# A change to a kernel

A Trainium2 kernel in Tile. Each change is traced through the code before it is run; then its result is given, and at the end why.

## The inputs

From the reference program:

~~~python
D_MODEL = 1024
BATCH = 1
SEQ = 1024
DEPTH = 2
N_A_LAYERS = DEPTH // 2
N_B_LAYERS = DEPTH - N_A_LAYERS
CHUNK = 128
A_WIDTH = 2 * D_MODEL
A_GROUPS = 8
A_GROUP_CH = A_WIDTH // A_GROUPS
HEAD_DIM = 64
N_Q_HEADS = D_MODEL // HEAD_DIM
N_KV_HEADS = 4
Q_PER_KV = N_Q_HEADS // N_KV_HEADS
B_WIDTH = N_Q_HEADS * HEAD_DIM
KV_WIDTH = N_KV_HEADS * HEAD_DIM
WINDOW = 128
BLOCK = 128
EPS = 1e-6
kernel_name = "yoco_gmlp_swa_sink_hybrid"
_drawn_inputs = setup_inputs
def setup_inputs(seed: int = 0) -> dict:
    key = jax.random.key(seed)
    ks = jax.random.split(key, 20)
    f32 = jnp.float32
    nrm = lambda k, shape, scale: jax.random.normal(k, shape, f32) * scale
    x = jax.random.normal(ks[0], (BATCH, SEQ, D_MODEL), f32)
    a_w_in = nrm(ks[1], (N_A_LAYERS, D_MODEL, 3 * A_WIDTH), D_MODEL ** -0.5)
    a_ln_g = 1.0 + nrm(ks[2], (N_A_LAYERS, A_WIDTH), 0.05)
    a_ln_b = nrm(ks[3], (N_A_LAYERS, A_WIDTH), 0.02)
    a_w_s = nrm(ks[4], (N_A_LAYERS, A_GROUPS, CHUNK, CHUNK), CHUNK ** -0.5)
    a_b_s = 1.0 + nrm(ks[5], (N_A_LAYERS, A_GROUPS, CHUNK), 0.1)
    a_w_out = nrm(ks[6], (N_A_LAYERS, A_WIDTH, D_MODEL), A_WIDTH ** -0.5)
    a_pre_g = 1.0 + nrm(ks[7], (N_A_LAYERS, D_MODEL), 0.05)
    a_post_g = 1.0 + nrm(ks[8], (N_A_LAYERS, D_MODEL), 0.05)
    kv_norm_g = 1.0 + nrm(ks[9], (D_MODEL,), 0.05)
    w_k = nrm(ks[10], (D_MODEL, KV_WIDTH), D_MODEL ** -0.5)
    w_v = nrm(ks[11], (D_MODEL, KV_WIDTH), D_MODEL ** -0.5)
    b_w_in = nrm(ks[12], (N_B_LAYERS, D_MODEL, 2 * B_WIDTH), D_MODEL ** -0.5)
    b_sinks = nrm(ks[13], (N_B_LAYERS, N_Q_HEADS), 0.5)
    b_w_out = nrm(ks[14], (N_B_LAYERS, B_WIDTH, D_MODEL), B_WIDTH ** -0.5)
    b_pre_g = 1.0 + nrm(ks[15], (N_B_LAYERS, D_MODEL), 0.05)
    b_post_g = 1.0 + nrm(ks[16], (N_B_LAYERS, D_MODEL), 0.05)
    return {"x": x, "a_w_in": a_w_in, "a_ln_g": a_ln_g, "a_ln_b": a_ln_b, "a_w_s": a_w_s,
            "a_b_s": a_b_s, "a_w_out": a_w_out, "a_pre_g": a_pre_g, "a_post_g": a_post_g,
            "kv_norm_g": kv_norm_g, "w_k": w_k, "w_v": w_v, "b_w_in": b_w_in, "b_sinks": b_sinks,
            "b_w_out": b_w_out, "b_pre_g": b_pre_g, "b_post_g": b_post_g}
def setup_inputs(seed=0):
    import zlib
    import numpy as np
    out = dict(_drawn_inputs(seed))
    spreads = {}
    factors = {'a_ln_b': 5.672}
    for name, (base, spread) in spreads.items():
        noise = np.random.default_rng([zlib.crc32(name.encode()), seed]).standard_normal(out[name].shape)
        drawn = base * np.exp(spread * noise) if base else spread * noise
        out[name] = __import__('jax').numpy.asarray(drawn.astype(out[name].dtype))
    for name, factor in factors.items():
        out[name] = (out[name] * factor).astype(out[name].dtype)
    return out
~~~

## The kernel

This version passes the check below. Parts that the changes do not touch are left out, as marked.

~~~python
from contextlib import ExitStack
import concourse.bass as bass
import concourse.tile as tile
from concourse import mybir
from concourse._compat import with_exitstack
F32 = mybir.dt.float32
F32R = mybir.dt.float32r
BF16 = mybir.dt.bfloat16
U32 = mybir.dt.uint32
AF = mybir.ActivationFunctionType
ALU = mybir.AluOpType
P = 128
D = 1024
S = 1024
TH = 512
NH = S // TH
KT = D // P
AW = 2048
CT = AW // P
G = 8
NB = S // P
EPS = 1e-6
G_PRE, G_LNG, G_LNB, G_KV, G_BPRE = 0, 8, 24, 40, 48
N_GAIN = 56
C_ID, C_BIAS, C_MERGE, C_PREV, C_QS = 0, 128, 640, 768, 896
N_CONST = 898
def step(*gens):
    for g in gens:
        next(g, None)
def chain(*gens):
    for g in gens:
        yield from g
def drain(g):
    for _ in g:
        pass
@with_exitstack
def tile_yoco(
    ctx: ExitStack,
    tc: tile.TileContext,
    x: bass.AP,
    xT: bass.AP,
# ... lines 42 to 52 left out
    sinks: bass.AP,
    consts: bass.AP,
    out: bass.AP,
):
    nc = tc.nc
    PS = bass.MemoryType.PSUM
    big = ctx.enter_context(tc.tile_pool(name="big", bufs=1))
    const = ctx.enter_context(tc.tile_pool(name="const", bufs=1))
    wpool = ctx.enter_context(tc.tile_pool(name="wpool", bufs=2))
    st = ctx.enter_context(tc.tile_pool(name="st", bufs=2))
    psum = ctx.enter_context(tc.tile_pool(name="psum", bufs=4, space=PS))
    dram = ctx.enter_context(tc.tile_pool(name="dram", bufs=1, space=bass.MemoryType.DRAM))
    def bank(tag, name):
        return psum.tile([P, 512], F32, tag=tag, name=name)
    h1d = [[dram.tile([P, D], F32, name=f"h1d{h}_{t}") for t in range(4)] for h in range(NH)]
    gn = const.tile([P, N_GAIN], F32, name="gn")
    nc.scalar.dma_start(out=gn, in_=gains)
    ident = const.tile([P, P], F32, name="ident")
    ones = const.tile([P, P], F32, name="ones")
    nc.vector.memset(ones, 1.0)
    small = const.tile([P, 5], F32, name="small")
# ... lines 74 to 76 left out
    def raw_tile(name):
        return wpool.tile([P, 1024], F32, tag="raw", name=f"raw_{name}", bufs=3)
    def wload(src, name):
        raw = raw_tile(name)
        nc.sync.dma_start(out=raw, in_=src)
        return raw
    def split(hi, lo, src):
        nc.scalar.activation(hi, src, AF.Copy)
        nc.vector.tensor_tensor(lo, src, hi.bitcast(F32), ALU.subtract)
    def split_scaled(hi, lo, src, g):
        nc.scalar.activation(hi, src, AF.Copy, scale=g)
        nc.vector.scalar_tensor_tensor(lo, src, g, hi.bitcast(F32), ALU.mult, ALU.subtract)
    class Weights:
        def __init__(self):
            self.order = []
            q, z = ([(wqz[i, m], "q") for m in range(8)] for i in range(2))
            kv = [(wkv[kp], f"kv{kp}") for kp in range(4)]
            self.order += q + kv + z + kv + q + z
            self.order += [(wo_b[gd, cp], "") for gd in range(2) for cp in range(4)]
            self.raw, self.done, self.at = [], [], 0
        def load(self, i):
            while len(self.raw) <= min(i, len(self.order) - 1):
                n = len(self.raw)
                src, kind = self.order[n]
                self.raw.append(wload(src, f"w{n}"))
        def split(self, i):
            while len(self.done) <= min(i, len(self.order) - 1):
                n = len(self.done)
                self.load(n)
                raw, kind = self.raw[n], self.order[n][1]
                hi = wpool.tile([P, 1024], F32R, tag="whi", name=f"whi{n}")
                lo = wpool.tile([P, 1024], F32R, tag="wlo", name=f"wlo{n}")
                halves = [slice(kk * 512, kk * 512 + 512) for kk in range(2)]
                if kind == "q":
                    rv = raw.rearrange("p (k c) -> p k c", k=KT)
                    g = gn[:, G_BPRE:G_BPRE + KT].unsqueeze(2).broadcast_to([P, KT, P])
                    nc.gpsimd.tensor_tensor(rv, rv, g, ALU.mult)
                if kind[:2] == "kv":
                    for kk, cs in enumerate(halves):
                        split_scaled(hi[:, cs], lo[:, cs], raw[:, cs], gain(G_KV, 2 * int(kind[2:]) + kk))
                else:
                    split(hi, lo, raw)
                self.done.append((hi, lo))
        def get(self):
            self.split(self.at)
            self.at += 1
            return self.done[self.at - 1]
        def ahead(self):
            self.split(self.at)
            self.load(self.at + 1)
    def gain(c, k):
        return gn[:, c + k:c + k + 1]
    weights = Weights()
    def wnext():
        w = weights.get()
        weights.ahead()
        return w
    def mm3(out, a_hi, a_lo, b_hi, b_lo, start, stop):
        nc.tensor.matmul(out, lhsT=a_hi, rhs=b_hi, start=start, stop=False, skip_group_check=True)
        nc.tensor.matmul(out, lhsT=a_hi, rhs=b_lo, start=False, stop=False, skip_group_check=True)
        nc.tensor.matmul(out, lhsT=a_lo, rhs=b_hi, start=False, stop=stop, skip_group_check=True)
    def pair(tag, name):
        return (big.tile([P, KT, TH], F32R, tag=tag + "a", name=name + "_hi"),
                big.tile([P, KT, TH], F32R, tag=tag + "b", name=name + "_lo"))
    def rstd(dst, ss, name, n=4):
        nc.vector.tensor_scalar(dst, ss, 1.0 / D, EPS, ALU.mult, ALU.add)
        nc.gpsimd.tensor_tensor(dst, dst, nhalf[:, :n], ALU.pow)
    def sumsq(acc, src, name):
        j = st.tile([P, src.shape[-1]], BF16, tag="junk", name=f"junk_{name}", bufs=1)
        nc.scalar.activation(j, src, AF.Square, accum_out=acc)
    def load_tok(src, name):
        t = st.tile([P, D], F32, tag="xt", name=name)
        nc.sync.dma_start(out=t, in_=src)
        return t
    def xrow(h, t):
        return x[h * TH + t * P:h * TH + (t + 1) * P, :]
    HT = KT // 2
    def add(out, a, b, op, eng=None):
        (eng or nc.vector).tensor_tensor(out, a, b, op)
    def copy(out, a):
        nc.scalar.activation(out, a, AF.Copy)
    def xrow(h, t):
        return x[h * TH + t * P:h * TH + (t + 1) * P, :]
    class Ring:
        def __init__(self, *places):
            self.places, self.at = places, 0
        def take(self, name):
            self.at += 1
            return self.places[(self.at - 1) % len(self.places)](name)
    def raw_of(pool, tag, bufs):
        return lambda name: pool.tile([P, 1024], F32, tag=tag, name=f"{tag}_{name}", bufs=bufs)
    def pair_of(pool, t, bufs):
        return lambda name: [pool.tile([P, 1024], F32R, tag=t + e, name=f"{t}{e}_{name}", bufs=bufs)
                             for e in ("hi", "lo")]
    def split_piece(ring, src, name):
        hi, lo = (t[:, 0:src.shape[-1]] for t in ring.take(name))
        split(hi, lo, src)
        return hi, lo
    def load(t, src):
        nc.sync.dma_start(out=t, in_=src)
        return t
    def sum_tile(name):
        return st.tile([P, 1024], F32, tag="xt", name=name)
    SLOT = {1: "P2a", 2: "P2b", 6: "P0a", 5: "P0b", 7: "P3a", 4: "P3b"}
    T = {}
    def t_alloc(m):
        if m in SLOT:
            t = big.tile([P, 2, HT, TH], F32R, tag=SLOT[m], name=f"T{m}")
            T[m] = (t[:, 0], t[:, 1])
        else:
            T[m] = tuple(big.tile([P, HT, TH], F32R, tag=f"P1_{i}", name=f"T{m}_{i}") for i in range(2))
    rx = [const.tile([P, 4], F32, name=f"rx{h}") for h in range(NH)]
    r1 = [const.tile([P, 4], F32, name=f"r1_{h}") for h in range(NH)]
    mv = const.tile([P, NB, 2], F32, name="mv")
    ve = const.tile([P, NB], F32, name="ve")
    vd = dram.tile([NB, P, AW], F32, name="vd")
    td = {m: dram.tile([8, P, TH], F32, name=f"td{m}") for m in range(1, 8)}
    def x_stats(h, raws):
        ss = const.tile([P, 4], F32, name=f"ssx{h}")
        for t in range(4):
            xs = load(raws.take(f"xs{h}_{t}"), xrow(h, t))
            sumsq(ss[:, t:t + 1], xs, f"x{h}_{t}")
            if t < 3:
                yield
        rstd(rx[h], ss, f"x{h}")
        yield
    bc = const.tile([P, NH, TH], F32, tag="gpost", name="bc")
    def broadcast_rstd():
        for h in range(NH):
            dg = sum_tile(f"dg{h}")[:, 0:512].rearrange("p (a b) -> p a b", a=4)
            for j in range(4):
                nc.vector.tensor_scalar(dg[:, j], ident, rx[h][:, j:j + 1], None, ALU.mult)
            ps = bank("s", f"bc{h}")
            nc.tensor.matmul(ps, lhsT=ones, rhs=dg.rearrange("p a b -> p (a b)"), start=True, stop=True)
            copy(bc[:, h], ps)
    uv_ctx = ExitStack()
    uv = uv_ctx.enter_context(tc.tile_pool(name="uv", bufs=1, reuse_waits="tile"))
    def shared(i, shape, dtype, name):
        return uv.tile(shape, dtype, tag=f"shared{i}", name=name)
    def v_layer(ahead):
        vp_ctx = ExitStack()
        vp = vp_ctx.enter_context(tc.tile_pool(name="vp", bufs=1, reuse_waits="tile"))
# ... lines 219 to 221 left out
        xa = big.tile([P, 2, HT, TH], F32, tag="P3b", name="xa")
        xb = big.tile([P, HT, TH], F32, tag="P1_1", name="xb")
        tch = big.tile([P, HT, TH], F32, tag="P1_0", name="tch")
        sch = None
        def xload(dst, l, j, k0, n):
            src = xT[(l * HT + k0) * P:(l * HT + k0 + n) * P, j * TH:(j + 1) * TH]
            nc.sync.dma_start(out=dst[:, k0:k0 + n], in_=src.rearrange("(k p) t -> p k t", p=P))
        def g(l, k):
            return gain(G_PRE, l * HT + k)
        def x22(u, name):
            r = raws.take(name).rearrange("p (k t) -> p k t", k=2)
            src = xT[(HT + 2 * u) * P:(HT + 2 * u + 2) * P, TH:2 * TH]
            nc.sync.dma_start(out=r, in_=src.rearrange("(k p) t -> p k t", p=P))
            return r
        def t_split(m, u, src):
            ks = slice(2 * u, 2 * u + 2)
            split(T[m][0][:, ks], T[m][1][:, ks], src)
        def t_prep(m, u):
# ... lines 240 to 242 left out
            if m in (1, 2):
                l = m - 1
                src = xa[:, 0] if m == 1 else xb
                for k in ks:
                    split_scaled(T[m][0][:, k], T[m][1][:, k], src[:, k], g(l, k))
            elif m == 5:
                for k in ks:
                    nc.scalar.activation(xa[:, 0, k], xa[:, 0, k], AF.Copy, scale=g(0, k))
                    nc.vector.scalar_tensor_tensor(tch[:, k], xa[:, 1, k], g(0, k), xa[:, 0, k],
                                                   ALU.mult, ALU.subtract)
# ... lines 253 to 271 left out
            def raw(i, n):
                return load(raws.take(f"{Q}{m}{u}_{i}{n}"), wv_in[2 * Q + i, n])
# ... lines 274 to 288 left out
        stats = vp.tile([P, NB, 4, 6], F32, name="bst")
        def emit(slot_, i, j, t, Q):
            qd = 2 * Q + i
            nc.vector.bn_stats(stats[:, 4 * j + t, qd], slot_)
            nc.scalar.dma_start(out=vd[4 * j + t, :, qd * 512:(qd + 1) * 512], in_=slot_)
        def done(out, src, i, j, t, Q):
            nc.scalar.activation(out, src, AF.Gelu_apprx_tanh, scale=rx[j][:, t:t + 1])
            emit(out, i, j, t, Q)
        ORDER = (1, 2, 5, 6, 7, 4, 3)
        steps = [(Q, m, u) for Q in range(2) for m in ORDER for u in range(2)]
        ready = {}
        def prep(n):
            nonlocal sch
            if n >= len(steps):
                return
            Q, m, u = steps[n]
            if (m, u) == (5, 0):
                sch = big.tile([P, HT, TH], F32, tag="P1_2", name=f"sch{Q}")
            if Q == 0:
                t_prep(m, u)
            ready[n] = s_prep(Q, m, u)
# ... lines 310 to 333 left out
        for n, (Q, m, u) in enumerate(steps):
# ... lines 335 to 362 left out
            for t in range(4):
# ... lines 364 to 370 left out
                elif m == 6:
                    if t == 0:
                        e6 = big.tile([P, 4, TH], F32, tag="P1_3", name=f"ve6_{Q}")
# ... lines 374 to 399 left out
    def uz_layer():
        w = pair_of(wpool, "w", 2)
        def half_of(i):
            def take(name):
                t = shared(i, [P, 2, 1024], F32R, f"uzhilo{i}_{name}")
                return [t[:, 0], t[:, 1]]
            return take
        pieces = Ring(w, half_of(0), w, half_of(1))
        slots, taken = [], [0]
        def slot():
            taken[0] += 1
            return slots[(taken[0] - 1) % len(slots)]
        quads = [(g, zz) for g in range(G) for zz in range(2)]
        raws, ops, acc = {}, {}, {}
        def fetch(q):
            if q < len(quads):
                g, zz = quads[q]
                raws[q] = [wload(wuz_in[zz, 2 * g + i], f"uz{q}_{i}") for i in range(2)]
        def prep1(q):
            if q >= len(quads):
                return
            r0, r1 = raws[q]
            ops[q] = {}
            hi, lo = split_piece(pieces, r0, f"g1_{q}")
            for i, m in enumerate((1, 2)):
                ops[q][m] = (hi[:, i * 512:(i + 1) * 512], lo[:, i * 512:(i + 1) * 512])
# ... lines 426 to 441 left out
        def prep3(q):
            if q >= len(quads):
                return
            f2, a22 = raws.pop(q)
            hi, lo = split_piece(pieces, f2, f"g3_{q}")
            for i, m in enumerate((7, 3)):
                ops[q][m] = (hi[:, i * 512:(i + 1) * 512], lo[:, i * 512:(i + 1) * 512])
            ops[q][4] = split_piece(pieces, a22, f"g4_{q}")
        def product(q, m, ps, first):
            hi, lo = ops[q][m]
            for k in range(HT):
                cs = slice(k * P, (k + 1) * P)
                mm3(ps, hi[:, cs], lo[:, cs], T[m][0][:, k], T[m][1][:, k], first and k == 0, k == HT - 1)
        def scale(s, j):
            add(s, s, bc[:, j], ALU.mult)
        grp = {}
        def group_consts(g):
            d = grp[g] = {}
            d["vg"] = vg = big.tile([P, NB, 256], F32, tag="P1_2", name=f"vg{g}")
            nc.sync.dma_start(out=vg, in_=vd[:, :, g * 256:(g + 1) * 256].rearrange("n p c -> p n c"))
            d["wc"] = wc = up.tile([P, P], F32, tag="wc", name=f"wc{g}", bufs=2)
            nc.sync.dma_start(out=wc, in_=ws_t[:, g])
            bsb = up.tile([P, P], F32, tag="bsb", name=f"bsb{g}", bufs=1)
# ... lines 465 to 469 left out
            for i in range(2):
                t1 = up.tile([P, P], F32, tag=f"t1{i}", name=f"t1_{g}{i}", bufs=1)
                nc.vector.scalar_tensor_tensor(t1, ps, gain(G_LNB, 2 * g + i), bsb, ALU.mult, ALU.add)
                d["t1"].append(t1)
        def normalise(g):
            vg = grp[g]["vg"]
            for n in range(NB):
                nc.vector.tensor_scalar(vg[:, n], vg[:, n], mv[:, n, 0:1], ve[:, n:n + 1], ALU.subtract, ALU.mult)
        def spatial(g, i, j):
            d = grp[g]
            ps = bank("s", f"sp{g}{i}{j}")
            psv = ps.rearrange("p (n t) -> p n t", n=4)
            for n in range(4):
                nc.tensor.matmul(psv[:, n], lhsT=d["vg"][:, 4 * j + n, i * P:(i + 1) * P], rhs=d["wc"],
                                 start=True, stop=True)
            nc.vector.scalar_tensor_tensor(psv, psv, gain(G_LNG, 2 * g + i),
                                           d["t1"][i].unsqueeze(1).broadcast_to([P, 4, P]), ALU.mult, ALU.add)
            u = d[0][i, j]
            add(u, u, ps, ALU.mult)
        def finish(g, i, j):
            z = grp[g][1][i, j]
            nc.scalar.activation(z, z, AF.Silu)
            add(z, z, grp[g][0][i, j], ALU.mult)
            m = {(0, 0): 1, (1, 0): 2, (1, 1): 3}.get((i, j))
            if m:
                nc.sync.dma_start(out=td[m][g], in_=z)
        def sums(g):
            z = grp[g][1]
            for m, d, a, b in ((5, (0, 1), (0, 1), (0, 0)), (6, (1, 1), (1, 1), (0, 1)),
                               (7, (0, 0), (1, 1), (0, 0)), (4, (1, 0), (1, 0), (1, 1))):
                add(z[d], z[a], z[b], ALU.subtract, nc.gpsimd)
                nc.sync.dma_start(out=td[m][g], in_=z[d])
        def second(q, c):
            a = bank("s", f"ua{q}")
            product(q, 2, a, True)
            add(c[0, 0], c[0, 0], a, ALU.add)
            scale(c[0, 0], 0)
# ... lines 507 to 513 left out
        up = up_ctx.enter_context(tc.tile_pool(name="up", bufs=1, reuse_waits="tile"))
        more = up.tile([P, 6, TH], F32, name="uz_slots")
        four = big.tile([P, 4, TH], F32, tag="P1_3", name="uz_slots4")
# ... lines 517 to 520 left out
        for q in range(len(quads) + 1):
# ... lines 522 to 541 left out
            if q > 0:
                product(q - 1, 3, pcc, False)
                add(pc[0, 1], pc[0, 1], pcc, ALU.add)
                scale(pc[0, 1], 1)
                if pz:
                    finish(pg, 0, 1)
                    sums(pg)
                    del grp[pg]
                else:
                    for i in range(2):
                        for j in range(2):
                            nc.scalar.activation(pc[i, j], pc[i, j], AF.Gelu_apprx_tanh)
                del ops[q - 1]
            if not live:
                break
            prep3(q)
            product(q, 6, b, False)
            c[0, 1] = slot()
            copy(c[0, 1], b)
            if zz:
                spatial(g, 0, 0)
                spatial(g, 0, 1)
                if not last:
                    finish(g, 0, 0)
            else:
                normalise(g)
            cc = bank("mm", f"uc{q}")
            product(q, 5, cc, True)
            prep2(q + 1)
            fetch(q + 2)
            if zz:
                spatial(g, 1, 0)
                spatial(g, 1, 1)
            product(q, 7, b, False)
            c[1, 1] = slot()
            copy(c[1, 1], b)
            add(c[1, 1], c[1, 1], cc, ALU.add)
            scale(c[1, 1], 1)
            if zz:
                finish(g, 1, 1)
# ... lines 582 to 588 left out
    def post_gain(src, name):
        g = const.tile([P, D], F32, tag="gpost", name=name)
        nc.sync.dma_start(out=g, in_=src.partition_broadcast(P))
        return g
    def yo_alloc(tags, name):
        t = [big.tile([P, 2, D], F32, tag=f"P1_{i}", name=f"{name}_{i}") for i in tags]
        return [t[i // 2][:, i % 2] for i in range(4)]
    def load_tok(src, name):
        t = st.tile([P, D], F32, tag="xt", name=name)
        nc.sync.dma_start(out=t, in_=src)
        return t
    def evac_out(yo, ss, ps, t, gd, gp, name):
        cs = slice(gd * 512, gd * 512 + 512)
        sumsq(ss[:, gd, t:t + 1], ps, f"{name}_{gd}_{t}")
        nc.vector.tensor_tensor(yo[:, cs], ps, gp[:, cs], ALU.mult)
    def chain_a(h, yo, ss, xs=None):
        r = const.tile([P, 4], F32, tag="rpa", name=f"rpa{h}")
        nc.vector.tensor_tensor(r, ss[:, 0], ss[:, 1], ALU.add)
        rstd(r, r, f"pa{h}")
        s1 = const.tile([P, 4], F32, tag="s1", name=f"s1_{h}")
        for t in range(4):
            xt = xs[t] if xs else load_tok(xrow(h, t), f"xa{h}_{t}")
            nc.vector.scalar_tensor_tensor(yo[t], yo[t], r[:, t:t + 1], xt, ALU.mult, ALU.add)
            nc.sync.dma_start(out=h1d[h][t], in_=yo[t])
            sumsq(s1[:, t:t + 1], yo[t], f"h1{h}_{t}")
            yield
        rstd(r1[h], s1, f"h1{h}")
        yield
    def norm_h1(h, n, yo=None):
        for t in range(4):
            if yo is None:
                xt = load_tok(h1d[h][t], f"hb{h}_{t}")
                src = xt
            else:
                xt = st.tile([P, D], F32, tag="xt", name=f"hb{h}_{t}")
                src = yo[t]
            nc.vector.tensor_scalar(xt, src, r1[h][:, t:t + 1], None, ALU.mult)
            yield
            for kq in range(2):
                ps = bank("s", f"nt{h}_{t}_{kq}").rearrange("p (k t) -> p k t", k=4)
                for k in range(4):
                    c = (kq * 4 + k) * P
                    nc.tensor.transpose(ps[:, k], xt[:, c:c + P], ident)
                sl = (slice(None), slice(kq * 4, kq * 4 + 4), slice(t * P, (t + 1) * P))
                split(n[0][sl], n[1][sl], ps)
            yield
    def out_layer():
        op_ctx = ExitStack()
        op = op_ctx.enter_context(tc.tile_pool(name="op", bufs=1, reuse_waits="tile"))
        gp = post_gain(a_post, "gpa")
        sch = op.tile([P, 8, TH], F32, name="scho")
        hl = [big.tile([P, 4, 1024], F32R, tag=t, name=f"ohilo{t}") for t in ("P0a", "P0b")]
        more = [big.tile([P, 4, 1024], F32, tag=t, name=f"oraw{t}") for t in ("P2a", "P2b")]
        w, raw = pair_of(wpool, "w", 2), raw_of(wpool, "raw", 3)
        def at(t, i, n):
            return lambda name: [t[:, j] for j in range(i, i + n)] if n > 1 else t[:, i]
        t_raws = Ring(*[at(more[0], i, 1) for i in range(4)])
        s_raws = Ring(raw, raw, raw, *[at(more[1], i, 1) for i in range(4)])
# ... lines 647 to 649 left out
        def t_prep(m, u):
            t = t_raws.take(f"t{m}{u}")
            load(t.rearrange("p (a b) -> p a b", a=2), td[m][2 * u:2 * u + 2].rearrange("a p b -> p a b"))
            return split_piece(t_pieces, t, f"t{m}{u}")
        def fetch(dst, u, i, l):
            src = wo_a[i, 2 * u:2 * u + 2, :, l * 512:(l + 1) * 512]
            return load(dst.rearrange("p (c d) -> p c d", c=2), src.rearrange("c p d -> p c d"))
        def s_view(u):
            return sch[:, 2 * u:2 * u + 2].rearrange("p a b -> p (a b)")
        def s_prep(m, u):
# ... lines 660 to 663 left out
            if m == 6:
                add(s, s, r, ALU.subtract, nc.gpsimd)
            elif m == 7:
                d = tmps.take(f"o{m}{u}")
                add(d, r, s, ALU.subtract, nc.gpsimd)
                s = d
            elif m == 5:
# ... lines 671 to 673 left out
            elif m == 3:
                add(s, r, s, ALU.subtract)
            else:
                s = r
            if m == 2:
                a22 = s_raws.take(f"o1_{u}")
                fetch(a22, u, 1, 1)
                add(s_view(u), s_view(u), a22, ALU.add, nc.gpsimd)
            return split_piece(s_pieces, s, f"s{m}{u}")
        steps = [(m, u) for m in (1, 2, 6, 7, 4, 5, 3) for u in range(4)]
        ready = {}
        def prep(n):
            if n < len(steps):
                ready[n] = (t_prep(*steps[n]), s_prep(*steps[n]))
        yo = [None, None]
        ss = [const.tile([P, 2, 4], F32, name=f"ssa{h}") for h in range(2)]
        side = iter(())
        half = [slice(0, 512), slice(512, 1024)]
        def done(t, i, j, dst):
            sumsq(ss[j][:, i, t:t + 1], dst, f"oa{i}{j}_{t}")
            add(dst, dst, gp[:, half[i]], ALU.mult)
        prep(0)
        prep(1)
        for u in range(4):
            fetch(s_view(u), u, 1, 0)
        for n, (m, u) in enumerate(steps):
            if (m, u) == (4, 0):
                xs = [load(op.tile([P, D], F32, tag="xo", name=f"xo{t}", bufs=2) if t > 1 else
                           st.tile([P, D], F32, tag="xt", name=f"xo{t}"), xrow(0, t)) for t in range(4)]
            if u == 0:
                if m == 1:
                    bank_b = [bank("s", f"ob_{t}") for t in range(4)]
                elif m in (2, 5):
                    bank_c = [bank("mm", f"oc{m}_{t}") for t in range(4)]
            ps = bank_b if m in (1, 6, 7, 4) else bank_c
            (thi, tlo), (shi, slo) = ready.pop(n)
            for kk in range(2):
                cs = slice(kk * 512, kk * 512 + 512)
                k = 2 * u + kk
                for t in range(4):
                    ts_ = slice(kk * 512 + t * P, kk * 512 + (t + 1) * P)
                    mm3(ps[t], thi[:, ts_], tlo[:, ts_], shi[:, cs], slo[:, cs],
                        m in (1, 2, 5) and k == 0, k == 7)
                step(side)
# ... lines 718 to 720 left out
            for t in range(4):
                if m == 1:
                    if t == 0:
                        yo[0] = yo_alloc((0, 1), "yoa0")
                    copy(yo[0][t][:, half[0]], ps[t])
                elif m == 2:
                    dst = yo[0][t][:, half[0]]
                    add(dst, dst, ps[t], ALU.add)
                    done(t, 0, 0, dst)
                elif m == 6:
                    if t == 0:
                        yo[1] = yo_alloc((2, 3), "yoa1")
                    copy(yo[1][t][:, half[0]], ps[t])
                elif m == 7:
                    copy(yo[1][t][:, half[1]], ps[t])
                elif m == 4:
                    evac_out(yo[0][t], ss[0], ps[t], t, 1, gp, "oa10")
                elif m == 5:
                    dst = yo[1][t][:, half[1]]
                    add(dst, dst, ps[t], ALU.add)
                    done(t, 1, 1, dst)
                else:
                    dst = yo[1][t][:, half[0]]
                    add(dst, dst, ps[t], ALU.add)
                    done(t, 0, 1, dst)
# ... lines 746 to 750 left out
        return n0, yo[1], ss[1]
    warm = bank("s", "warm")
    for _ in range(8):
        nc.tensor.matmul(warm[:, 0:P], lhsT=ones, rhs=ones, start=True, stop=True)
    nc.scalar.dma_start(out=ident, in_=consts[:, C_ID:C_ID + P])
    uz = uz_layer()
    v_layer(uz)
    drain(uz)
    uv_ctx.close()
    n0, yo, ss = out_layer()
    bp = ctx.enter_context(tc.tile_pool(name="bp", bufs=1))
    bias = bp.tile([P, 4, P], F32, name="bias")
    nc.sync.dma_start(out=bias.rearrange("p a b -> p (a b)"), in_=consts[:, C_BIAS:C_BIAS + 512])
    mrg = bp.tile([P, P], F32, name="mrg")
    nc.sync.dma_start(out=mrg, in_=consts[:, C_MERGE:C_MERGE + P])
    mprev = bp.tile([P, P], F32, name="mprev")
    nc.sync.dma_start(out=mprev, in_=consts[:, C_PREV:C_PREV + P])
    neg = bp.tile([P, P], F32, name="neg")
    nc.vector.memset(neg, -1e30)
    kh = [bp.tile([P, 2, S], F32R, name=f"kh{i}") for i in range(2)]
    kl = bp.tile([P, 2, S], F32R, name="kl")
    qsc = bp.tile([P, 2], F32, name="qsc")
    nc.sync.dma_start(out=qsc, in_=consts[:, C_QS:C_QS + 2])
    snk = bp.tile([P, 4, 4], F32, name="snk")
    nc.sync.dma_start(out=snk.rearrange("p a b -> p (a b)"), in_=sinks.partition_broadcast(P))
    half = [slice(0, 64), slice(64, P)]
    vt = big.tile([P, NB, 256], F32, tag="P1_1", name="vt")
    def qz_tile(h, which, m, n):
        hi, lo = wnext()
        ps = bank("mm", f"qz{h}_{which}_{m}")
        for k in range(KT):
            cs = slice(k * P, (k + 1) * P)
            mm3(ps, hi[:, cs], lo[:, cs], n[0][:, k], n[1][:, k], k == 0, k == KT - 1)
            if k % 2 == 1 and k < KT - 1:
                yield
        return ps
    def q_phase(h, n, q):
        for m in range(8):
            ps = yield from qz_tile(h, 0, m, n)
            for par in range(2):
                rw, ot = half[par], half[1 - par]
                g = qsc[rw, m // 4:m // 4 + 1]
                nc.scalar.activation(q[par][rw, m], ps[rw], AF.Copy, scale=g)
                nc.vector.scalar_tensor_tensor(q[par][ot, m], ps[rw], g, q[par][rw, m].bitcast(F32),
                                               ALU.mult, ALU.subtract)
            yield
    def z_phase(h, n, z, m0, m1):
        for m in range(m0, m1):
            ps = yield from qz_tile(h, 1, m, n)
            zt = z[m // 4]
            nc.scalar.activation(zt[:, m % 4], ps, AF.Copy)
            if m % 2 == 1:
                zs = zt[:, m % 4 - 1:m % 4 + 1]
                nc.scalar.activation(zs, zs, AF.Silu)
            yield
    def kv_phase(h, n):
        pk = [bank("mm", f"pk{h}_{i}") for i in range(2)]
        pv = [bank("mm", f"pv{h}_{i}") for i in range(2)]
        for kp in range(4):
            hi, lo = wnext()
            for kk in range(2):
                k = 2 * kp + kk
                o = kk * 512
                nh, nl = n[0][:, k], n[1][:, k]
                for i in range(2):
                    cs = slice(o + i * P, o + (i + 1) * P)
                    mm3(pk[i], hi[:, cs], lo[:, cs], nh, nl, k == 0, k == KT - 1)
                yield
                vs = slice(o + 256, o + 512)
                for t4 in range(4):
                    ts_ = slice(t4 * P, (t4 + 1) * P)
                    mm3(pv[t4 // 2][:, (t4 % 2) * 256:(t4 % 2) * 256 + 256], nh[:, ts_], nl[:, ts_],
                        hi[:, vs], lo[:, vs], k == 0 and t4 % 2 == 0, k == KT - 1 and t4 % 2 == 1)
                yield
        hs = slice(h * TH, (h + 1) * TH)
        for i in range(2):
            for par in range(2):
                rw, ot = half[par], half[1 - par]
                nc.scalar.activation(kh[par][rw, i, hs], pk[i][rw], AF.Copy)
                nc.scalar.activation(kh[par][ot, i, hs], pk[i][rw], AF.Copy)
                nc.vector.tensor_tensor(kl[rw, i, hs], pk[i][rw], kh[par][rw, i, hs].bitcast(F32), ALU.subtract)
            nc.vector.tensor_copy(vt[:, h * 4 + 2 * i:h * 4 + 2 * i + 2].rearrange("p a b -> p (a b)"), pv[i])
    class Unit:
        def __init__(self, b, p, gp, q, z):
            self.b, self.p, self.gp, self.q, self.z = b, p, gp, q, z
            self.id = f"{b}_{p}_{gp}"
        def scores(self):
            b, p, gp, q = self.b, self.p, self.gp, self.q
            bs_ = slice((b % 4) * P, (b % 4 + 1) * P)
            w0 = 0 if b > 0 else P
            pr = bp.tile([P, 4, P + 1], F32, tag="pr", name=f"pr{self.id}", bufs=2)
            mx = bp.tile([P, 2, 2], F32, tag="mx", name=f"mx{self.id}", bufs=2)
            nc.vector.tensor_copy(pr[:, :, P].rearrange("p (a b) -> p a b", a=2),
                                  snk[:, 2 * p:2 * p + 2, 2 * gp:2 * gp + 2])
            pss = []
            for par in range(2):
                pss.append(bank("s", f"s{self.id}_{par}").rearrange("p (g s) -> p g s", g=2))
            ks = slice(b * P - P + w0, (b + 1) * P)
            for g in range(2):
                m = p * 4 + gp * 2 + g
                for par in range(2):
                    nc.tensor.matmul(pss[par][:, g, w0:256], lhsT=q[par][:, m, bs_], rhs=kh[par][:, p, ks],
                                     start=g == 0, stop=False, skip_group_check=True)
            for g in range(2):
                m = p * 4 + gp * 2 + g
                for par in range(2):
                    rw = half[par]
                    nc.tensor.matmul(pss[par][:, g, w0:256], lhsT=q[par][rw, m, bs_], rhs=kl[rw, p, ks],
                                     start=False, stop=g == 1, skip_group_check=True)
            for par in range(2):
                ps = pss[par]
                c = ps[:, :, P:256]
                nc.vector.copy_predicated(c, mrg.bitcast(U32).unsqueeze(1).broadcast_to([P, 2, P]),
                                          ps[:, :, 0:P] if b > 0 else neg.unsqueeze(1).broadcast_to([P, 2, P]))
                kv = 2 * p + par
                for g in range(2):
                    gg = 2 * gp + g
                    nc.vector.tensor_tensor_reduce(pr[:, 2 * par + g, 0:P], c[:, g], bias[:, gg], 4.0 ** -kv,
                                                   snk[:, kv, gg:gg + 1], ALU.add, ALU.max, mx[:, par, g:g + 1])
            nm = bp.tile([P, 2, 2], F32, tag="nm", name=f"nm{self.id}", bufs=2)
            dn = bp.tile([P, 2, 2], F32, tag="dn", name=f"dn{self.id}", bufs=2)
            nc.vector.tensor_scalar(nm, mx, -1.0, None, ALU.mult)
            for i in range(4):
                nc.scalar.activation(pr[:, i], pr[:, i], AF.Exp, bias=nm[:, i // 2, i % 2:i % 2 + 1],
                                     accum_out=dn[:, i // 2, i % 2:i % 2 + 1])
            self.pr, self.dn = pr, dn
        def normalise(self):
            dn, pv = self.dn, self.pr[:, :, 0:P]
            nc.vector.reciprocal(dn, dn)
            nc.vector.tensor_tensor(pv, pv, dn.rearrange("p a b -> p (a b)").unsqueeze(2).broadcast_to([P, 4, P]),
                                    ALU.mult)
        def transposes(self):
            pt = bank("s", f"pt{self.id}")
            for i in range(4):
                nc.tensor.transpose(pt[:, i * P:(i + 1) * P], self.pr[:, i, 0:P], ident)
            ptv = pt.rearrange("p (a b) -> p a b", a=4)
            self.pc = pc = bp.tile([P, 4, P], F32, tag="pc", name=f"pc{self.id}")
            nc.scalar.activation(pc, ptv, AF.Copy)
            nc.gpsimd.affine_select(pc, pc, [[0, 4], [1, P]], ALU.is_ge, 0.0, base=0, channel_multiplier=-1)
            if self.b > 0:
                self.pp = bp.tile([P, 4, P], F32, tag="pp", name=f"pp{self.id}")
                nc.vector.tensor_tensor(self.pp, ptv, mprev.unsqueeze(1).broadcast_to([P, 4, P]), ALU.mult)
        def values(self):
            b, p, gp, q, z = self.b, self.p, self.gp, self.q, self.z
            bs_ = slice((b % 4) * P, (b % 4 + 1) * P)
            o = bank("s", f"o{self.id}")
            for par in range(2):
                kv = 2 * p + par
                rw = slice(par * 64, par * 64 + 64)
                gs = slice(2 * par, 2 * par + 2)
                vs = slice(kv * 64, kv * 64 + 64)
                nc.tensor.matmul(o[rw, 0:256], lhsT=vt[:, b, vs],
                                 rhs=self.pc[:, gs].rearrange("p a b -> p (a b)"), start=True, stop=b == 0)
                if b > 0:
                    nc.tensor.matmul(o[rw, 0:256], lhsT=vt[:, b - 1, vs],
                                     rhs=self.pp[:, gs].rearrange("p a b -> p (a b)"), start=False, stop=True)
            ms = slice(p * 4 + gp * 2, p * 4 + gp * 2 + 2)
            yt = bp.tile([P, 2, P], F32, tag="pp", name=f"yt{self.id}")
            nc.vector.tensor_tensor(yt, o[:, 0:256].rearrange("p (a b) -> p a b", a=2),
                                    z[p][:, gp * 2:gp * 2 + 2, bs_], ALU.mult)
            split(q[0][:, ms, bs_], q[1][:, ms, bs_], yt)
    def attn(h, q, z, fill, total, late=0):
        taken = [0, 0]
        n = 30 if late else 36
        def more():
            taken[0] += 1
            while taken[1] < min(total, total * taken[0] / n) + late * max(0, taken[0] - n):
                taken[1] += 1
                step(fill)
        units = [Unit(b, p, gp, q, z) for p in range(2) for gp in range(2) for b in range(4 * h, 4 * h + 4)]
        for i in range(len(units) + 2):
            if i < len(units):
                units[i].scores()
# ... lines 924 to 931 left out
    def out_b0(y, yo, gp):
        ss = const.tile([P, 2, 4], F32, tag="ss", name="ssb0")
        for gd in range(2):
            ps = [bank("mm", f"ob0_{gd}_{t}") for t in range(4)]
            for cp in range(4):
                hi, lo = wnext()
                for j in range(2):
                    m = 2 * cp + j
                    cs = slice(j * 512, j * 512 + 512)
                    for t in range(4):
                        ts_ = slice(t * P, (t + 1) * P)
                        mm3(ps[t], y[0][:, m, ts_], y[1][:, m, ts_], hi[:, cs], lo[:, cs], m == 0, m == 7)
                        if t == 1:
                            yield
# ... lines 946 to 949 left out
    def final(h, t, yo, ss):
        er = const.tile([P, 2], F32, tag="ef", name=f"ef{h}_{t}", bufs=2)
        e, r = er[:, 0:1], er[:, 1:2]
        nc.vector.tensor_scalar(e, ss[:, 0, t:t + 1], 1.0 / D, EPS, ALU.mult, ALU.add)
        nc.vector.tensor_scalar(r, ss[:, 1, t:t + 1], 1.0 / D, e, ALU.mult, ALU.add)
        nc.gpsimd.tensor_tensor(r, r, nhalf[:, 0:1], ALU.pow)
        xt = load_tok(h1d[h][t], f"hf{h}_{t}")
        for i in range(2):
            cs = slice(i * 512, i * 512 + 512)
            nc.vector.scalar_tensor_tensor(yo[:, cs], yo[:, cs], r, xt[:, cs], ALU.mult, ALU.add)
            if (h, t) == (1, 3) or i == 1:
                cs = cs if (h, t) == (1, 3) else slice(0, D)
                nc.sync.dma_start(out=out[h * TH + t * P:h * TH + (t + 1) * P, cs], in_=yo[:, cs])
    def out_b1(y, yo, gp, ss0, yo0):
        ss = const.tile([P, 2, 4], F32, tag="ss", name="ssb1")
        for gd in range(2):
            w = pair("P2" if gd == 0 else "P0", f"wob{gd}")
            wv = [a.rearrange("p (c j) d -> p c j d", j=2) for a in w]
            for cp in range(4):
                raw = wload(wo_b[gd, cp], f"ob1_{gd}_{cp}").rearrange("p (j d) -> p j d", j=2)
                split(wv[0][:, cp], wv[1][:, cp], raw)
            for t in range(4):
                ps = bank("mm", f"ob1_{gd}_{t}")
                ts_ = slice(t * P, (t + 1) * P)
                for m in range(8):
                    mm3(ps, y[0][:, m, ts_], y[1][:, m, ts_], w[0][:, m], w[1][:, m], m == 0, m == 7)
# ... lines 976 to 978 left out
                if gd == 0:
                    final(0, t, yo0[t], ss0)
                else:
                    final(1, t, yo[t], ss)
                yield
# ... lines 984 to 993 left out
    z0, z1 = ([big.tile([P, 4, TH], F32, tag=f"P1_{2 * i}", name=f"z{h}_{i}") for i in range(2)]
# ... lines 995 to 1003 left out
    def tail():
        yo = yo_alloc((3, 0), "yb0")
        ss = yield from out_b0(q0, yo, gp)
        yield from out_b1(q1, yo_alloc((1, 2), "yb1"), gp, ss, yo)
# ... lines 1008 to 1010 left out
def _layouts(i):
    import numpy as np
    def c(a):
        return np.ascontiguousarray(a)
# ... lines 1015 to 1021 left out
        i["a_pre_g"][0], i["a_ln_g"][0], i["a_ln_b"][0], i["kv_norm_g"], i["b_pre_g"][0])]).T
    wst = i["a_w_s"][0].transpose(2, 0, 1)
    kv = np.concatenate([i["w_k"], i["w_v"]], axis=1)
    kv = kv.reshape(4, 2, P, 512).transpose(0, 2, 1, 3).reshape(4, P, 1024)
    qz = i["b_w_in"][0].reshape(8, P, 2, 2, 2, 4, 64).transpose(2, 3, 5, 1, 0, 4, 6).reshape(2, 8, P, 1024)
    wob = i["b_w_out"][0].reshape(2, 2, 4, 64, D).transpose(0, 2, 1, 3, 4)
    wob = wob.reshape(4, 2, P, 2, 512).transpose(3, 0, 2, 1, 4).reshape(2, 4, P, 1024)
    r = np.arange(P)[:, None]
    j = np.arange(P)[None, :]
    dist = np.where(j <= r, r - j, r - j + P).astype(f)
    slopes = np.array([2.0 ** (-8.0 * (h + 1) / 16) for h in range(4)], f)
    cst = np.zeros((P, N_CONST), f)
    cst[:, C_ID:C_ID + P] = np.eye(P, dtype=f)
    cst[:, C_BIAS:C_BIAS + 512] = (-slopes[None, :, None] * dist[:, None, :]).reshape(P, 512)
    cst[:, C_MERGE:C_MERGE + P] = (j > r).astype(f)
    cst[:, C_PREV:C_PREV + P] = (r > j).astype(f)
    for p in range(2):
        cst[0:64, C_QS + p] = 0.125 * 4.0 ** (2 * p)
        cst[64:P, C_QS + p] = 0.125 * 4.0 ** (2 * p + 1)
    return {
        "x": c(i["x"][0]), "xT": c(i["x"][0].T), "wv_in": c(v), "wuz_in": c(uz), "wo_a": c(wo),
        "gains": c(gains), "a_post": c(i["a_post_g"][0]), "b_post": c(i["b_post_g"][0]),
        "ws_t": c(wst), "bs": c(i["a_b_s"][0].reshape(-1)), "wkv": c(kv), "wqz": c(qz), "wo_b": c(wob),
        "sinks": c(i["b_sinks"][0]), "consts": cst,
    }
def kernel(**inputs):
    import numpy as _np
    import concourse.bacc as _bacc
    import concourse.tile as _tile
    from concourse import mybir as _mybir
    from concourse.bass_utils import run_bass_kernel_spmd as _run
    nc = _bacc.Bacc("TRN2", target_bir_lowering=False, num_devices=1)
    arrays, args = {}, []
    for name, a in _layouts({k: _np.asarray(v) for k, v in inputs.items()}).items():
        arrays[f"in_{name}_dram"] = a
        args.append(nc.dram_tensor(f"in_{name}_dram", a.shape, _mybir.dt.from_np(a.dtype), kind="ExternalInput").ap())
    args.append(nc.dram_tensor("out_0_dram", (S, D), F32, kind="ExternalOutput").ap())
    with _tile.TileContext(nc) as tc:
        tile_yoco(tc, *args)
    r = _run(nc, [arrays], core_ids=[0])
    return _np.ascontiguousarray(r.results[0]["out_0_dram"])[None]
~~~

## The check

Each version is built for the chip and then run in the instruction-level simulator with its race detector on. The run must end, and the outputs must be finite and agree with the reference within bounds. A version can fail by a data race, a semaphore race, a deadlock, NaN or inf, wrong values, a read of memory that it has not written, or a refusal by the build. The simulator fills memory that was never written with NaN and refuses most reads of bytes that still belong to an earlier tile. Tile gives a tile its slot at its first write; tiles of one tag take their slots in the order in which the code first writes them, while other ready work may be reordered; a deadlock over slots is found when the kernel is built.

## Change 1, to the kernel above

~~~diff
--- before.py
+++ after.py
@@ -22,8 +22,8 @@
 EPS = 1e-6
 G_PRE, G_LNG, G_LNB, G_KV, G_BPRE = 0, 8, 24, 40, 48
 N_GAIN = 56
-C_ID, C_BIAS, C_MERGE, C_PREV, C_QS = 0, 128, 640, 768, 896
-N_CONST = 898
+C_ID, C_BIAS, C_MERGE, C_QS = 0, 128, 640, 768
+N_CONST = 770
 def step(*gens):
     for g in gens:
         next(g, None)
@@ -763,9 +763,7 @@
     nc.sync.dma_start(out=bias.rearrange("p a b -> p (a b)"), in_=consts[:, C_BIAS:C_BIAS + 512])
     mrg = bp.tile([P, P], F32, name="mrg")
     nc.sync.dma_start(out=mrg, in_=consts[:, C_MERGE:C_MERGE + P])
-    mprev = bp.tile([P, P], F32, name="mprev")
-    nc.sync.dma_start(out=mprev, in_=consts[:, C_PREV:C_PREV + P])
-    neg = bp.tile([P, P], F32, name="neg")
+    neg = bp.tile([P, 1], F32, name="neg")
     nc.vector.memset(neg, -1e30)
     kh = [bp.tile([P, 2, S], F32R, name=f"kh{i}") for i in range(2)]
     kl = bp.tile([P, 2, S], F32R, name="kl")
@@ -773,8 +771,13 @@
     nc.sync.dma_start(out=qsc, in_=consts[:, C_QS:C_QS + 2])
     snk = bp.tile([P, 4, 4], F32, name="snk")
     nc.sync.dma_start(out=snk.rearrange("p a b -> p (a b)"), in_=sinks.partition_broadcast(P))
+    nc.vector.tensor_scalar(snk, snk, -1.0, None, ALU.mult)
     half = [slice(0, 64), slice(64, P)]
     vt = big.tile([P, NB, 256], F32, tag="P1_1", name="vt")
+    vt8 = bp.tile([P, 256], F32, name="vt8")
+    nc.vector.memset(vt[half[1], 0], 0.0)
+    def vrows(sh, i, cs):
+        return vt[half[sh], i, cs] if i < NB else vt8[half[sh], cs]
     def qz_tile(h, which, m, n):
         hi, lo = wnext()
         ps = bank("mm", f"qz{h}_{which}_{m}")
@@ -829,7 +832,15 @@
                 nc.scalar.activation(kh[par][rw, i, hs], pk[i][rw], AF.Copy)
                 nc.scalar.activation(kh[par][ot, i, hs], pk[i][rw], AF.Copy)
                 nc.vector.tensor_tensor(kl[rw, i, hs], pk[i][rw], kh[par][rw, i, hs].bitcast(F32), ALU.subtract)
-            nc.vector.tensor_copy(vt[:, h * 4 + 2 * i:h * 4 + 2 * i + 2].rearrange("p a b -> p (a b)"), pv[i])
+            b = h * 4 + 2 * i
+            pvv = pv[i].rearrange("p (a b) -> p a b", a=2)
+            lo, up = half
+            nc.scalar.activation(vt[lo, b:b + 2], pvv[lo], AF.Copy)
+            if b + 2 < NB:
+                nc.vector.tensor_copy(vt[up, b + 1:b + 3], pvv[up])
+            else:
+                nc.vector.tensor_copy(vt[up, b + 1], pvv[up, 0])
+                nc.vector.tensor_copy(vt8[up], pvv[up, 1])
     class Unit:
         def __init__(self, b, p, gp, q, z):
             self.b, self.p, self.gp, self.q, self.z = b, p, gp, q, z
@@ -865,13 +876,11 @@
                 kv = 2 * p + par
                 for g in range(2):
                     gg = 2 * gp + g
-                    nc.vector.tensor_tensor_reduce(pr[:, 2 * par + g, 0:P], c[:, g], bias[:, gg], 4.0 ** -kv,
-                                                   snk[:, kv, gg:gg + 1], ALU.add, ALU.max, mx[:, par, g:g + 1])
-            nm = bp.tile([P, 2, 2], F32, tag="nm", name=f"nm{self.id}", bufs=2)
+                    nc.vector.tensor_tensor_reduce(pr[:, 2 * par + g, 0:P], c[:, g], bias[:, gg], -(4.0 ** -kv),
+                                                   snk[:, kv, gg:gg + 1], ALU.add, ALU.min, mx[:, par, g:g + 1])
             dn = bp.tile([P, 2, 2], F32, tag="dn", name=f"dn{self.id}", bufs=2)
-            nc.vector.tensor_scalar(nm, mx, -1.0, None, ALU.mult)
             for i in range(4):
-                nc.scalar.activation(pr[:, i], pr[:, i], AF.Exp, bias=nm[:, i // 2, i % 2:i % 2 + 1],
+                nc.scalar.activation(pr[:, i], pr[:, i], AF.Exp, bias=mx[:, i // 2, i % 2:i % 2 + 1], scale=-1.0,
                                      accum_out=dn[:, i // 2, i % 2:i % 2 + 1])
             self.pr, self.dn = pr, dn
         def normalise(self):
@@ -886,26 +895,34 @@
             ptv = pt.rearrange("p (a b) -> p a b", a=4)
             self.pc = pc = bp.tile([P, 4, P], F32, tag="pc", name=f"pc{self.id}")
             nc.scalar.activation(pc, ptv, AF.Copy)
-            nc.gpsimd.affine_select(pc, pc, [[0, 4], [1, P]], ALU.is_ge, 0.0, base=0, channel_multiplier=-1)
-            if self.b > 0:
-                self.pp = bp.tile([P, 4, P], F32, tag="pp", name=f"pp{self.id}")
-                nc.vector.tensor_tensor(self.pp, ptv, mprev.unsqueeze(1).broadcast_to([P, 4, P]), ALU.mult)
+            self.pm = pm = bp.tile([P, 4, 64], F32, tag="pm", name=f"pm{self.id}")
+            for sh in range(2):
+                rw = half[sh]
+                d = pc[rw, :, rw]
+                sg = 1 - 2 * sh
+                if sh or self.b > 0:
+                    nc.gpsimd.affine_select(pm[rw], d, [[0, 4], [-sg, 64]], ALU.is_gt if sh == 0 else ALU.is_ge,
+                                            0.0, base=0, channel_multiplier=sg)
+                nc.gpsimd.affine_select(d, d, [[0, 4], [sg, 64]], ALU.is_ge if sh == 0 else ALU.is_gt,
+                                        0.0, base=0, channel_multiplier=-sg)
         def values(self):
             b, p, gp, q, z = self.b, self.p, self.gp, self.q, self.z
             bs_ = slice((b % 4) * P, (b % 4 + 1) * P)
             o = bank("s", f"o{self.id}")
+            cols = [slice((2 * p + par) * 64, (2 * p + par) * 64 + 64) for par in range(2)]
+            gs = [slice(2 * par, 2 * par + 2) for par in range(2)]
             for par in range(2):
-                kv = 2 * p + par
-                rw = slice(par * 64, par * 64 + 64)
-                gs = slice(2 * par, 2 * par + 2)
-                vs = slice(kv * 64, kv * 64 + 64)
-                nc.tensor.matmul(o[rw, 0:256], lhsT=vt[:, b, vs],
-                                 rhs=self.pc[:, gs].rearrange("p a b -> p (a b)"), start=True, stop=b == 0)
-                if b > 0:
-                    nc.tensor.matmul(o[rw, 0:256], lhsT=vt[:, b - 1, vs],
-                                     rhs=self.pp[:, gs].rearrange("p a b -> p (a b)"), start=False, stop=True)
+                nc.tensor.matmul(o[half[par], 0:256], lhsT=vt[:, b, cols[par]],
+                                 rhs=self.pc[:, gs[par]].rearrange("p a b -> p (a b)"),
+                                 start=True, stop=False, skip_group_check=True)
+            for par in range(2):
+                for sh in range(0 if b > 0 else 1, 2):
+                    ov = o[half[par], 0:256].rearrange("p (a b) -> p a b", a=2)
+                    nc.tensor.matmul(ov[:, :, half[sh]], lhsT=vrows(sh, b + 2 * sh - 1, cols[par]),
+                                     rhs=self.pm[half[sh], gs[par]],
+                                     start=False, stop=sh == 1, skip_group_check=True)
             ms = slice(p * 4 + gp * 2, p * 4 + gp * 2 + 2)
-            yt = bp.tile([P, 2, P], F32, tag="pp", name=f"yt{self.id}")
+            yt = bp.tile([P, 2, P], F32, tag="yt", name=f"yt{self.id}")
             nc.vector.tensor_tensor(yt, o[:, 0:256].rearrange("p (a b) -> p a b", a=2),
                                     z[p][:, gp * 2:gp * 2 + 2, bs_], ALU.mult)
             split(q[0][:, ms, bs_], q[1][:, ms, bs_], yt)
@@ -1034,7 +1051,6 @@
     cst[:, C_ID:C_ID + P] = np.eye(P, dtype=f)
     cst[:, C_BIAS:C_BIAS + 512] = (-slopes[None, :, None] * dist[:, None, :]).reshape(P, 512)
     cst[:, C_MERGE:C_MERGE + P] = (j > r).astype(f)
-    cst[:, C_PREV:C_PREV + P] = (r > j).astype(f)
     for p in range(2):
         cst[0:64, C_QS + p] = 0.125 * 4.0 ** (2 * p)
         cst[64:P, C_QS + p] = 0.125 * 4.0 ** (2 * p + 1)
~~~

### Trace

1. Hunks in order.
- Constants: `C_PREV` goes, `C_QS` 896 → 768, `N_CONST` 898 → 770.
- `mprev` and its DMA go; `neg` shrinks from [P, P] to [P, 1].
- `snk` is negated in place; new tile `vt8` [P, 256]; memset of `vt[64:128, 0]`; helper `vrows`.
- `kv_phase`: `pv[i]` is evacuated in halves, lower rows to slot b, upper rows to slot b+1, the last into `vt8`.
- `scores`: max becomes min on negated scores; `nm` goes; Exp takes `scale=-1.0`, `bias=mx`.
- `transposes`: `pp` goes; new `pm` [P, 4, 64], filled by `affine_select` per half.
- `values`: one full matmul per `par`, then 64-row matmuls on `pm`, all into bank `o`; `yt` moves to tag "yt".
- `_layouts`: the `C_PREV` fill goes.

2. Constants. `C_MERGE` covers 640..767 and `C_QS` covers 768..769, total 770. Host fill and DMA both use `C_QS`, so they agree.

3. `neg`. The read is unchanged: `neg.unsqueeze(1).broadcast_to([P, 2, P])`. The shape [P,1,1] broadcasts with step 0 on both later dims, and the one element per partition is memset to -1e30. Every value read is defined.

4. Softmax sign. Before, pr = (c+bias)·s and mx = max(snk, pr). Now pr' = -(c+bias)·s and mx' = min(-snk, pr') = -mx. The sink column `pr[:, :, P]` is copied from the negated `snk`. Exp gives exp(-pr' + mx') = exp(pr - mx), and exp(snk - mx) for the sink. For b = 0 masked entries are +1e30·s, never the minimum, and exp of their negative is 0. The values match the old ones.

5. `vt` layout. h=0,i=0: b=0, lower rows to slots 0,1, upper rows to 1,2. i=1: b=2, lower 2,3, upper 3,4. h=1,i=0: lower 4,5, upper 5,6. h=1,i=1: b=6, `b + 2 < NB` is false, so lower 6,7, upper of block 6 to slot 7, upper of block 7 to `vt8[up]`. Slot n holds the lower rows of block n and the upper rows of block n-1; slot 0's upper rows are the memset zero. `vt8[lo]` is never written; `vrows` reaches `vt8` only at i = 8, which is b=7, sh=1, rows `half[1]`. For h=0, b=3, sh=1 reads slot 4 upper, written by h=0,i=1.

6. Does the early memset move the slot claim of tag "P1_1" into a cycle? `vt` is now first written right after allocation, while `yoa0_1` held that tag in `out_layer`. Its last readers sit in lines 746 to 750, left out; no finding is drawn.

7. Two engines on `pv[i]`. ScalarE reads partitions 0..63 and VectorE reads 64..127 of one bank: quadrants 0,1 against 2,3. The Trainium skill, "PSUM — Partial Sum Buffer", states that different quadrants of one bank run clean for two engines. No conflict here.

8. Masks. `pc[j, r]` holds the current-block weight for j ≤ r and the previous-block weight for j > r.
- Rows 0..63, columns 64..127: j < r, current block, and the main matmul pairs them with slot b lower = block b. Correct.
- Rows 64..127, columns 0..63: j > r, previous block, paired with slot b upper = block b-1; for b=0 the weights are 0 and `vt` is 0. Correct.
- sh=0 (sg=1): `pm` keeps ch - col > 0, previous block, paired with slot b-1 lower. `d` keeps col - ch ≥ 0, current block.
- sh=1 (sg=-1): `pm` keeps col - ch ≥ 0, current block, paired with slot b+1 upper = block b. `d` keeps ch - col > 0, previous block.
For sh=1 this needs ch counted from the access pattern's first partition; the Trainium skill does not say how `affine_select` counts it. With absolute counting the values would be wrong. `pm[rw]` reads `d` before `d` is overwritten, on the same partitions, and Tile tracks that dependency. For b=0, `pm[0:64]` is unwritten and `range(0 if b > 0 else 1, 2)` skips it.

9. Written-bits of `o`. par=0 starts with `start=True` on quadrants 0,1, par=1 on quadrants 2,3; neither clears the other. The later `start=False` matmuls add onto columns within 0:256, whose bits are set. Accumulation is sound if the writes do not overlap in time.

10. Row tiles in `values`. For b=1 the TensorE sequence into bank `o` is:
- main par=0: K = partitions 0..127, output 0..63;
- main par=1: K 0..127, output 64..127;
- par=0, sh=0: `vt[0:64, 0, cols]`, `pm[0:64]`, row tile 0, output `o[0:64]`, columns 0:64 and 128:192;
- par=0, sh=1: `vt[64:128, 2, cols]`, `pm[64:128]`, row tile 64, output `o[0:64]`, columns 64:128 and 192:256;
- par=1, sh=0: row tile 0, output `o[64:128]`;
- par=1, sh=1: row tile 64, output `o[64:128]`.
Question: can the sh=0 and sh=1 matmuls of one `par` write the bank at once? They are adjacent in the queue, both K=64, at different row positions, and they write the same bank and the same quadrants. The Trainium skill, "TensorE: Matmul & The Clock Gate", states that matmuls in distinct row groups run concurrently, starting a few ns apart; in-order start and end does not exclude overlap. The PSUM page of the Trainium skill states that two TensorE writes from different row tiles of one tiling mode into one bank × quadrant raise the collision error, with at least 4 fp32 columns; here each writes 128. Disjoint columns do not help, since the guard is by bank × quadrant.

11. Does anything order them? Both are TensorE instructions on one PSUM tile, and Tile gives such a pair queue order only, insufficient across row tiles. No semaphore or other instruction is written between them. `skip_group_check=True` concerns accumulation groups, adding no wait. By contrast `scores` puts its row-tile matmuls on `kl[rw]` into `pss[0]` and `pss[1]`, one bank per row tile. For b=0 only sh=1 runs, so the first conflicting pair is unit b=1, p=0, gp=0, and it recurs for b = 2..7.

12. Remaining places. Space in `bp`, per partition: freed `mprev` 512, `neg` 480, "pp" 2048, `nm` 64 bytes; added `vt8` 1024, `pm` 1024, `yt` 1024. No net growth. With `pp` gone, the VectorE read of `pt` goes and only the ScalarE copy holds that bank. `yt` has its own tag and is written before `split` reads it. GpSimd touches SBUF only. `pc` and `pm` have one slot each, as `pc` and `pp` did; the order in `attn` is left out.

13. Weighing. The layout, masks and softmax arithmetic hold, subject to the channel counting in step 8, which could show only as wrong values at the end of the run. The slot question of step 6 rests on unseen lines. The pair in step 10 is unordered on every schedule and is met at the first unit with b=1. The forecast is a PSUM bank conflict between row tiles 0 and 64 in bank `o`.

Verdict before the run: it fails with a data race (chance of passing: 17 in 100).

### Result

The version failed with a data race.

~~~text
PsumBankConflict: PSUM bank conflict (core 0): PE WRITE(o1_0_0_5881) and the earlier PE WRITE(o1_0_0_5881) both use PSUM bank 1, partitions 0-31, and nothing orders them: the earlier instruction is PE instruction #3402 and engine PE is only synchronized with PE instructions through #3366. PSUM collision: two Tensor Engine matmuls from different row tiles (stationary operands at SBUF partitions 0 and 64, tiling mode 64x64) write the same PSUM bank quadrant (partitions 0-63 and 0-63) without ordering. The PE array runs different row tiles of one tiling mode concurrently; on trn2 this is NRT error 1004 (PSUM_COLLISION) at 4 or more fp32 columns per matmul and silently wrong sums at 1-2 columns.
Prior Instruction I-5884 :  PE Matmult out=[dt.float32@o1_0_0_5881_set:[[512, 64], [128, 2], [1, 64]]] in=[dt.float32@pm1_0_0_5817_set:[[256, 64], [1, 128]], dt.float32@vt_4973_set:[[2048, 64], [1, 64]]] start_tensor_calc=False stop_tensor_calc=False tile_size=(64, 64) tile_position=(0, 0) 
Current Instruction I-5885 :  PE Matmult out=[dt.float32@o1_0_0_5881_set+64:[[512, 64], [128, 2], [1, 64]]] in=[dt.float32@pm1_0_0_5817_set+16384:[[256, 64], [1, 128]], dt.float32@vt_4973_set+131584:[[2048, 64], [1, 64]]] start_tensor_calc=False stop_tensor_calc=True tile_size=(64, 64) tile_position=(64, 0) 
~~~

## Trying a fix

Steps 10 and 11 found this: I-5884 and I-5885 are the par=0 matmuls of unit `1_0_0`, at tile positions (0, 0) and (64, 0), both writing bank 1, partitions 0-63. Each `sh` needs its own bank, because queue order cannot separate row tiles; `scores` already does so per `par`.

~~~diff
--- before.py
+++ after.py
@@ -909,21 +909,22 @@
             b, p, gp, q, z = self.b, self.p, self.gp, self.q, self.z
             bs_ = slice((b % 4) * P, (b % 4 + 1) * P)
-            o = bank("s", f"o{self.id}")
+            o = [bank("s", f"o{self.id}_{sh}")[:, 0:128].rearrange("p (a b) -> p a b", a=2) for sh in range(2)]
             cols = [slice((2 * p + par) * 64, (2 * p + par) * 64 + 64) for par in range(2)]
             gs = [slice(2 * par, 2 * par + 2) for par in range(2)]
             for par in range(2):
-                nc.tensor.matmul(o[half[par], 0:256], lhsT=vt[:, b, cols[par]],
-                                 rhs=self.pc[:, gs[par]].rearrange("p a b -> p (a b)"),
-                                 start=True, stop=False, skip_group_check=True)
+                for sh in range(2):
+                    nc.tensor.matmul(o[sh][half[par]], lhsT=vt[:, b, cols[par]],
+                                     rhs=self.pc[:, gs[par], half[sh]],
+                                     start=True, stop=b == 0 and sh == 0, skip_group_check=True)
             for par in range(2):
                 for sh in range(0 if b > 0 else 1, 2):
-                    ov = o[half[par], 0:256].rearrange("p (a b) -> p a b", a=2)
-                    nc.tensor.matmul(ov[:, :, half[sh]], lhsT=vrows(sh, b + 2 * sh - 1, cols[par]),
+                    nc.tensor.matmul(o[sh][half[par]], lhsT=vrows(sh, b + 2 * sh - 1, cols[par]),
                                      rhs=self.pm[half[sh], gs[par]],
-                                     start=False, stop=sh == 1, skip_group_check=True)
+                                     start=False, stop=True, skip_group_check=True)
             ms = slice(p * 4 + gp * 2, p * 4 + gp * 2 + 2)
             yt = bp.tile([P, 2, P], F32, tag="yt", name=f"yt{self.id}")
-            nc.vector.tensor_tensor(yt, o[:, 0:256].rearrange("p (a b) -> p a b", a=2),
-                                    z[p][:, gp * 2:gp * 2 + 2, bs_], ALU.mult)
+            for sh in range(2):
+                nc.vector.tensor_tensor(yt[:, :, half[sh]], o[sh],
+                                        z[p][:, gp * 2:gp * 2 + 2, bs_][:, :, half[sh]], ALU.mult)
             split(q[0][:, ms, bs_], q[1][:, ms, bs_], yt)
     def attn(h, q, z, fill, total, late=0):
~~~

Bank `o[0]` receives only row tile 0 beside the full-height matmuls, and `o[1]` only row tile 64, so no such pair shares a bank. A unit now takes five "s" tiles instead of four, from four slots, but each is read within the method that writes it, so no cycle of slots is expected. The channel counting of `affine_select` on rows 64 to 127 stays the main open risk, as wrong values. Chance of passing: 84 in 100.

The patched version passed the check.

The run confirms that one bank per `sh` removes the conflict and that the outputs agree within bounds; the patched version was not run on a chip. The patch cures the fault and keeps `pm`, `vt8` and the shifted `vt` layout. It takes one more "s" bank per unit, splits the two full-height matmuls of a unit into four, and splits the multiply into `yt` into two. A bank per `sh` is one cure and not the only one: a wait between the two row tiles would also order them. The `kl[rw, p, ks]` matmuls in `scores` already have a bank per row tile, so they need no mending.

## Why change 1 failed

Row tiles of one tiling mode run concurrently and must not write one bank quadrant unordered, as the message and the PSUM page of the Trainium skill state; disjoint columns do not help. Before the change, every matmul into `o` contracted over 128 partitions, so there was no second row tile. A chip would be harmed too: 128 columns is above the 4 at which error 1004 is raised (not run on a chip).

The trace in hindsight. Steps 9, 10 and 11 decided it: step 9 made the accumulation depend on writes that do not overlap in time, and steps 10 and 11 showed that nothing keeps them apart.

Step 6 rested on left-out lines; the results settle it, since a deadlock over slots is found at the build, and both versions were built and run. The doubt of step 8 is settled too: the patched version keeps the `affine_select` calls that start at partition 64, and its values agree with the reference, so in the simulator the channels are counted from the first partition of the access pattern. The `attn` order of step 12 is still not shown, but the build of the patched version, with a fifth "s" tile per unit, found no deadlock in it.

To carry over. When a change splits a 128-row contraction into matmuls on partition halves, list the row tile, bank and quadrants of each pair, neighbouring or not. Two row tiles of one tiling mode must not write one bank quadrant unordered, even on disjoint columns: give them separate banks or separate quadrants, or put a wait between them. Where each half fills its own columns, splitting the output by those columns gives each row tile a bank with no extra addition.
